# A change to a kernel

A Trainium2 kernel in raw Bass. Each change is traced through the code before it is run; then its result is given, and at the end why.

## The inputs

From the reference program:

~~~python
D_MODEL = 1024
BATCH = 1
SEQ = 256
DEPTH = 2
DEC_BATCH = 8
DEC_SEQ = 8
PAST_LEN = 1024
PAGE_SIZE = 128
N_A_LAYERS = DEPTH // 2
N_B_LAYERS = DEPTH - N_A_LAYERS
H_A = 8
DK_A = D_MODEL // (2 * H_A)
DV_A = D_MODEL // H_A
QK_W = H_A * DK_A
V_W = H_A * DV_A
IN_A_W = 2 * QK_W + 2 * V_W + 2 * H_A
CHUNK = 64
H_B = 8
HD_B = D_MODEL // H_B
QB_W = H_B * HD_B
BLOCK = 256
TOPK = 3
Q_BLOCK = 64
D_FF = 4 * D_MODEL
ALPHA = (2.0 * DEPTH) ** 0.25
BETA = (8.0 * DEPTH) ** -0.25
LN_EPS = 1e-5
F32 = jnp.float32
kernel_name = "yoco_mlstm_moba_decoder_step"
_drawn_inputs = setup_inputs
def setup_inputs(seed: int = 0) -> dict:
    key = jax.random.key(seed)
    ks = jax.random.split(key, 20)
    nrm = jax.random.normal
    n_pages = PAST_LEN // PAGE_SIZE
    n_used = DEC_BATCH * n_pages
    n_pool = (5 * n_used + 3) // 4
    page_table = jax.random.permutation(ks[0], n_pool)[:n_used].reshape(DEC_BATCH, n_pages).astype(jnp.int32)
    x_prompt = nrm(ks[1], (BATCH, SEQ, D_MODEL), F32)
    x_sample = nrm(ks[2], (DEC_BATCH, DEC_SEQ, D_MODEL), F32)
    state_C = 0.5 * nrm(ks[3], (N_A_LAYERS, DEC_BATCH, H_A, DK_A, DV_A), F32)
    state_n = nrm(ks[4], (N_A_LAYERS, DEC_BATCH, H_A, DK_A), F32)
    state_m = nrm(ks[5], (N_A_LAYERS, DEC_BATCH, H_A), F32)
    cache_k = nrm(ks[6], (n_pool, PAGE_SIZE, H_B, HD_B), F32)
    cache_v = nrm(ks[7], (n_pool, PAGE_SIZE, H_B, HD_B), F32)
    in_scale = jnp.concatenate([jnp.ones((2 * QK_W,), F32), jnp.full((V_W,), BETA, F32),
                                jnp.ones((V_W + 2 * H_A,), F32)]) * (D_MODEL ** -0.5)
    w_in_a = nrm(ks[8], (N_A_LAYERS, D_MODEL, IN_A_W), F32) * in_scale
    b_gate_a = jnp.concatenate([0.1 * nrm(ks[9], (N_A_LAYERS, H_A), F32),
                                3.0 + jax.random.uniform(ks[10], (N_A_LAYERS, H_A), F32, 0.0, 3.0)], axis=-1)
    w_out_a = nrm(ks[11], (N_A_LAYERS, V_W, D_MODEL), F32) * (V_W ** -0.5 * BETA)
    w_q_b = nrm(ks[12], (N_B_LAYERS, D_MODEL, QB_W), F32) * (D_MODEL ** -0.5)
    w_out_b = nrm(ks[13], (N_B_LAYERS, QB_W, D_MODEL), F32) * (QB_W ** -0.5 * BETA)
    kv_scale = jnp.concatenate([jnp.ones((QB_W,), F32), jnp.full((QB_W,), BETA, F32)]) * (D_MODEL ** -0.5)
    w_kv = nrm(ks[14], (D_MODEL, 2 * QB_W), F32) * kv_scale
    w_up = nrm(ks[15], (DEPTH, D_MODEL, D_FF), F32) * (D_MODEL ** -0.5)
    w_down = nrm(ks[16], (DEPTH, D_FF, D_MODEL), F32) * (D_FF ** -0.5 * BETA)
    ln_g = 1.0 + 0.02 * nrm(ks[17], (DEPTH, 2, D_MODEL), F32)
    ln_b = 0.02 * nrm(ks[18], (DEPTH, 2, D_MODEL), F32)
    return {"x_prompt": x_prompt, "x_sample": x_sample, "state_C": state_C, "state_n": state_n,
            "state_m": state_m, "cache_k": cache_k, "cache_v": cache_v, "page_table": page_table,
            "w_in_a": w_in_a, "b_gate_a": b_gate_a, "w_out_a": w_out_a, "w_q_b": w_q_b,
            "w_out_b": w_out_b, "w_kv": w_kv, "w_up": w_up, "w_down": w_down,
            "ln_g": ln_g, "ln_b": ln_b}
def setup_inputs(seed=0):
    import zlib
    import numpy as np
    out = dict(_drawn_inputs(seed))
    spreads = {}
    factors = {}
    for name, (base, spread) in spreads.items():
        noise = np.random.default_rng([zlib.crc32(name.encode()), seed]).standard_normal(out[name].shape)
        drawn = base * np.exp(spread * noise) if base else spread * noise
        out[name] = jnp.asarray(drawn.astype(out[name].dtype))
    for name, factor in factors.items():
        out[name] = (out[name] * factor).astype(out[name].dtype)
    return out
~~~

## The kernel

This version passes the check below. Parts that the changes do not touch are left out, as marked.

~~~python
import numpy as np
import concourse.bass as bass
from concourse import mybir
from contextlib import ExitStack
F32 = mybir.dt.float32
F32R = mybir.dt.float32r
I32 = mybir.dt.int32
ALU = mybir.AluOpType
ACT = mybir.ActivationFunctionType
AX = mybir.AxisListType
DM = 1024
# ... lines 12 to 22 stand in the diff
QSCALE = 128.0 ** -0.5
Q_QK, Q_V, Q_O, Q_WOA, Q_MLP0, Q_WK, Q_WV, Q_WQ, Q_WOB, Q_MLP1, N_QUADS = 0, 1, 2, 3, 4, 12, 13, 14, 15, 16, 24
UPS = [Q_MLP0 + 2 * g for g in range(4)] + [Q_MLP1 + 2 * g for g in range(4)]
ACT_QUADS = sorted([Q_QK, Q_V, Q_O, Q_WK, Q_WV, Q_WQ] + UPS)
NT = 8 * N_QUADS
RAW, SPL = 4, 4
SLOPES = [2.0 ** -(h + 1) for h in range(H)]
def constants():
    p = np.arange(128)
    ident = np.eye(128, dtype=np.float32)
# ... lines 33 to 56 left out
    slope = sl[4 * np.arange(2)[None, :] + j[:, None]]
# ... lines 58 to 67 left out
def bcast(ap, axis, n):
    v = ap.unsqueeze(axis)
    shape = list(v.shape)
    shape[axis] = n
# ... lines 72 to 74 left out
        self.eng, self.sem, self.n, self.shift = eng, sem, 0, 0
# ... lines 76 to 79 left out
def evac(t):
    q = t // 8
    mine = q in ACT_QUADS
    before = sum(1 for x in range(q) if (x in ACT_QUADS) == mine)
    return (0 if mine else 1), 8 * before + t % 8 + 1
def build(nc, x_prompt, x_sample, state_C, state_n, state_m, cache_k, cache_v, page_table,
# ... lines 86 to 89 left out
    with ctx:
        at = [nc.sbuf_base + (-nc.sbuf_base) % 64]
        top = nc.sbuf_usable_end
        def put(name, shape, dt=F32, where=at):
            size = 4 * int(np.prod(shape[1:]))
            t = nc.alloc_sbuf_tensor_at(name, shape, dt, offset=where[0])
            where[0] += size + (-size) % 32
            assert where[0] <= top, (name, where[0], top)
            return t
        raw2_at = at[0] + 2 * 8192
        raw = [put(f"raw{i}", [128, 8, 256]) for i in range(RAW)]
# ... lines 101 to 106 stand in the diff
        HH = put("h_hi", [128, NC8, T], F32R)
        HL = put("h_lo", [128, NC8, T], F32R)
        QA = put("q_attn", [128, H, T], F32, qk_at)
# ... lines 110 to 115 stand in the diff
        SQ = put("xx", [128, T])
        base = put("base", [128, 264])
        ident, ones, bmask = base[:, 0:128], base[:, 128:256], base[:, 256:264]
        lnT = put("ln_cols", [128, 64])
        bg = put("b_gate", [40, 1])
        table = put("page_table", [1, NB * PAGES], I32)
        phase_const = [at[0]]
        cat = put("attn_tables", [128, 384 + 1024 + 256 + 2 + 8])
        dist, keys, bias_own = cat[:, 0:384], cat[:, 384:1408], cat[:, 1408:1664]
        slope, nidx = cat[:, 1664:1666], cat[:, 1666:1674]
# ... lines 126 to 128 left out
        phase = at[0]
# ... lines 130 to 137 left out
        WGL = put("wg_lo", [128, 8, 128], F32R, ewk)
# ... lines 139 to 157 left out
        m0 = small[:, 0:8]
        ael = small[:, 8:16]
        mnew = small[:, 16:25]
        atr = put("a_rows", [8, TS], F32, a)
# ... lines 162 to 178 stand in the diff
        var = put("ln_var", [128, T], F32, ln_at)
# ... lines 180 to 200 stand in the diff
        def sem(name):
            return ctx.enter_context(nc.semaphore(name))
        s_raw = [sem(f"raw_loaded{i}") for i in range(RAW)]
        s_hi, s_lo, s_mm = sem("w_hi_split"), sem("w_lo_split"), sem("tile_done")
        s_ev = [sem("act_emptied"), sem("dve_emptied")]
        s_x, s_base, s_ml, s_gw, s_ln, s_n0, s_c0, s_at, s_tab = [
            sem(n) for n in ("x_in", "base_in", "mlstm_in", "gate_w_in", "ln_in", "n0_in", "c0_in", "attn_in", "table_in")]
        s_m0 = sem("m0_in")
        s_xt, s_xh, s_xl, s_xf = sem("x_turned"), sem("x_hi_done"), sem("x_lo_done"), sem("x_copied")
        s_lnt, s_lnc = sem("ln_turned"), sem("ln_copied")
        s_d, s_a, s_p = sem("dve_own"), sem("act_own"), sem("pool_own")
        s_gz, s_gh, s_gl, s_gp = sem("gate_zeroed"), sem("gate_hi"), sem("gate_lo"), sem("gate_done")
        s_gabs, s_gln, s_mt, s_emn, s_wsl, s_ws, s_al, s_aex = [
            sem(n) for n in ("gate_abs", "gate_log", "m_rows", "emn_rows", "ws_log", "ws_rows", "a_log", "a_rows_done")]
        s_colp, s_col = sem("cols_turned"), sem("cols_copied")
        s_bcp, s_bc = sem("pairs_cast"), sem("pairs_used")
        s_vt, s_vc = sem("v_turned"), sem("v_copied")
        s_sp, s_D, s_E, s_W = sem("mS_done"), sem("decay_log"), sem("decay_exp"), sem("weights_done")
        s_emp, s_emc, s_num, s_hg, s_hh, s_hl = [
            sem(n) for n in ("emn_cast", "emn_copied", "num_done", "gated", "h_hi_done", "h_lo_done")]
        s_kt, s_wk, s_km, s_cp, s_cadd, s_np, s_nadd = [
            sem(n) for n in ("k_tokens", "wsk_done", "wsk_masked_done", "c_product", "c_added", "n_product", "n_added")]
        s_cae = sem("c_decayed")
        s_sq = sem("relu_squared")
        s_st, s_lnp, s_var, s_rs, s_t, s_F, s_al2 = [
            sem(n) for n in ("sums_done", "stats_cast", "var_done", "rstd_guess", "centred", "ln_out", "x_scaled")]
        s_tp, s_tc, s_tv = sem("turn_done"), sem("turn_copied"), sem("v_turn_copied")
# ... lines 228 to 245 stand in the diff
        win = w_in_a[0]
        def wsrc(u):
            q, j = u // 4, u % 4
            c = 256 * j
            w, c0 = {Q_QK: (win, 0), Q_V: (win, 1024), Q_O: (win, 2048), Q_WOA: (w_out_a[0], 0),
                     Q_WK: (w_kv, 0), Q_WV: (w_kv, 1024), Q_WQ: (w_q_b[0], 0), Q_WOB: (w_out_b[0], 0)}[q]
            return lhs_k(w[:, c0 + c:c0 + c + 256])
        @block.sync
        def _(sp):
            def load_unit(u, src, more=0):
                if isinstance(more, int) and u < RAW:
                    pass
                else:
                    sp.wait_ge(s_lo, 2 * (u - RAW) + 2 + 2 * more)
                sp.dma_start(raw[u % RAW][:, :, :], src).then_inc(s_raw[u % RAW], 16)
            sp.dma_start(base[:, :], c_base).then_inc(s_base, 16)
            sp.dma_start(VT[:, 0:2, :], x_prompt[0].rearrange("(t p) c -> p t c", p=128)).then_inc(s_x, 16)
# ... lines 263 to 276 left out
            sp.dma_start(table[:, :], page_table.rearrange("b p -> (b p)").unsqueeze(0)).then_inc(s_tab, 16)
# ... lines 278 to 283 left out
            def mlp_loads(first, m):
                with sp.Fori(0, 4) as g:
                    for j in range(4):
                        load_unit(4 * first + j, lhs_k(w_up[m][:, bass.ds(g * 1024 + 256 * j, 256)]), 8 * g)
                    for j in range(4):
                        load_unit(4 * first + 4 + j,
                                  lhs_k(w_down[m][bass.ds(g * 1024, 1024), 256 * j:256 * j + 256]), 8 * g)
            mlp_loads(Q_MLP0, 0)
            for u in range(4 * Q_WK, 4 * Q_WK + 4):
                load_unit(u, wsrc(u))
# ... lines 294 to 330 stand in the diff
            mm = nc.tensor.matmul
            def dense(t, hi, lo, chunk_ready=None, turn=0, ev_shift=0, wait_ev=True):
                if wait_ev and t >= 2:
                    e, n = evac(t - 2)
                    pe.wait_ge(s_ev[e], n + ev_shift)
                pe.wait_ge(s_lo, t + 1 + 16 * turn)
                out = ps[t % 2][:, 0:T]
                for k in range(8):
                    if chunk_ready is not None:
# ... lines 340 to 342 left out
                    last = mm(out, WL[t % SPL][:, k, :], hi[:, k, :], start=False, stop=(k == 7))
                last.then_inc(s_mm, 1)
# ... lines 345 to 350 left out
            for n in range(8):
# ... lines 352 to 354 left out
                bank = ps[2 + n % 2]
# ... lines 356 to 361 left out
            for k in range(8):
# ... lines 363 to 365 left out
                last = mm(ps[5][:, 0:T], WGL[:, k, :], XH[:, k, :], start=False, stop=(k == 7))
# ... lines 367 to 370 left out
            for j in range(4):
                last = nc.tensor.transpose(ps[7][:, 352 + 8 * j:360 + 8 * j], n0[:, 128 * j:128 * j + 128],
# ... lines 373 to 380 left out
            for j in range(4):
                s = sel[:, (8 + j) * 128:(9 + j) * 128]
                mm(ps[7][:, 64 + 64 * j:128 + 64 * j], s, atr[:, :], start=True, stop=True)
                last = mm(ps[7][:, 320 + 8 * j:328 + 8 * j], s, ael, start=True, stop=True)
# ... lines 385 to 430 left out
            def state_step(i):
# ... lines 432 to 446 left out
                if 4 <= i < 8:
                    j = i - 4
                    pe.wait_ge(s_km, j + 1)
                    for half in range(2):
                        bank = ps[6 + half]
                        if j >= 1:
                            pe.wait_ge(s_cadd, 2 * j - 1 + half)
                        for bb in range(4):
                            b = 4 * half + bb
                            for h2 in range(2):
                                h = 2 * j + h2
                                last = mm(bank[64 * h2:64 * h2 + 64, 128 * bb:128 * bb + 128],
# ... lines 459 to 481 left out
            def kv_turn(i):
                n = i % 8
                if i < 8:
                    pe.wait_ge(s_ev[0], evac(8 * Q_WK + n)[1])
                    src = KA[:, n, :]
                else:
                    pe.wait_ge(s_ev[0], evac(8 * Q_WV + n)[1])
                    src = FR[n % 2]
# ... lines 490 to 513 left out
            def p_out(h):
                pe.wait_ge(s_pTc, h + 1)
                pe.wait_ge(s_tv, 8)
                if h >= 1:
                    pe.wait_ge(s_pA, h)
                c = slice(128 * h, 128 * h + 128)
                mm(ps[6][:, 0:256], VT[:, 0, c], PTt[h % 2][:, 0:256], start=True, stop=True)
                mm(ps[6][:, 128:256], VT[:, 1, c], PTt[h % 2][:, 256:384], start=False, stop=True,
                   skip_group_check=True).then_inc(s_pV, 1)
            def p_step(i):
                if 0 <= i - 2 < H:
                    p_out(i - 2)
                if 0 <= i - 1 < H:
                    p_turn(i - 1)
                if 0 <= i < H:
                    p_scores(i)
            for n in range(8):
                dense(8 * Q_WQ + n, XH, XL)
                if n == 0:
# ... lines 533 to 627 stand in the diff
            ln_stats(2)
            mlp(Q_MLP1, 32, 40)
            ln_stats(3)
            for n in range(8):
# ... lines 632 to 634 left out
                turn3(ps[4 + n % 2], X[:, n, :]).then_inc(s_tp, 1)
        @block.scalar
        def _(act):
# ... lines 638 to 738 left out
            def ln(l, last=False):
# ... lines 740 to 742 left out
                for n in range(8):
# ... lines 744 to 746 left out
                    src = LT[(n // 2) % 2][:, n % 2, :]
# ... lines 748 to 813 left out
            def p_copy(h):
# ... lines 815 to 817 left out
                A(PTt[h % 2][:, :], ps[3][:, 0:384], ACT.Copy).then_inc(s_pTc, 1)
            def p_step(i):
                if 0 <= i - 2 < H:
                    act.wait_ge(s_pV, i - 2 + 1)
                    A(AT[:, i - 2, :], ps[6][:, 0:256], ACT.Copy).then_inc(s_pA, 1)
                if 0 <= i - 1 < H:
                    p_copy(i - 1)
                if 0 <= i < H:
                    p_exp(i)
            for n in range(8):
                t = 8 * Q_WQ + n
                A(QA[:, n, :], tile(t), ACT.Copy, scale=QSCALE).then_inc(s_ev[0], 1)
                split(t + 4)
                p_step(n - 1)
                if n == 3:
# ... lines 833 to 884 stand in the diff
            ln(2)
            act.wait_ge(s_al2, 24)
            mlp_last(Q_MLP1)
            ln(3, True)
            ys = y_sample.rearrange("b t c -> (b t) c")
            for n in range(8):
                i = 16 + n
                act.wait_ge(s_tp, i + 1)
                act.wait_ge(s_to[n % 2], 32 * 4 + 32 * (n // 2))
                A(KO[n % 2][:, 0:2, :], ps[4 + n % 2][:, 0:256].rearrange("p (t c) -> p t c", t=2), ACT.Copy)
                A(KO[n % 2][0:64, 2, :], ps[4 + n % 2][0:64, 256:384], ACT.Copy).then_inc(s_tc, 1)
                act.wait_ge(s_tc, 8 + n + 1)
                act.dma_start(y_prompt[0, :, 128 * n:128 * n + 128].rearrange("(t p) d -> p t d", p=128),
                              KO[n % 2][:, 0:2, :]).then_inc(s_to[n % 2], 16)
                act.dma_start(ys[:, 128 * n:128 * n + 128], KO[n % 2][0:64, 2, :]).then_inc(s_to[n % 2], 16)
            for i in range(2):
                act.wait_ge(s_to[i], 32 * 8)
            act.wait_ge(s_out, 16 * outs[0])
        @block.vector
        def _(dve):
# ... lines 905 to 1024 left out
            def residual(t, turn=0, scale=None):
                n = t % 8
                dve.wait_ge(s_mm, t + 1 + 16 * turn)
                if scale is None:
                    ins = V.tensor_tensor(X[:, n, :], X[:, n, :], ps[t % 2][:, 0:T], ALU.add)
                else:
                    ins = V.scalar_tensor_tensor(X[:, n, :], X[:, n, :], scale, ps[t % 2][:, 0:T], ALU.mult, ALU.add)
# ... lines 1032 to 1120 left out
            def p_max(h):
# ... lines 1122 to 1127 left out
                V.tensor_reduce(st[:, 1:2], pl[:, 128:384], AX.X, ALU.max, negate=True).then_inc(s_pmx, 1)
            def p_norm(h):
# ... lines 1130 to 1132 left out
                V.tensor_scalar(pl[:, 0:128], pl[:, 0:128], st[:, 4:5], None, ALU.mult).then_inc(s_pnm, 1)
                V.tensor_scalar(pl[:, 128:384], pl[:, 128:384], st[:, 5:6], None, ALU.mult).then_inc(s_pnm, 1)
            def p_step(i):
                if 0 <= i < H:
                    p_max(i)
                if 0 <= i < H:
                    p_norm(i)
            for n in range(8):
                split(8 * Q_WQ + n + 3)
                if n == 0:
# ... lines 1143 to 1208 stand in the diff
                residual(8 * Q_WOB + n)
                split(8 * Q_WOB + n + 3)
            ln(2)
            with dve.Fori(0, 3) as g:
# ... lines 1213 to 1216 left out
        def _(pool):
            G = nc.gpsimd
            own = Own(pool, s_p)
            def sums(l, q, n):
                pool.wait_ge(s_ev[1], evac(8 * q + n)[1])
# ... lines 1222 to 1230 left out
            def scaled(l):
                for n in range(8):
                    pool.wait_ge(s_F, 8 * l + n + 1)
                    G.tensor_scalar(X[:, n, :], FR[n % 2][:, :], ALPHA, 1.0, ALU.mult, ALU.mult).then_inc(s_al2, 1)
            pool.wait_ge(s_num, H)
            for j in range(4):
                c = C0[:, j, :, :]
                G.tensor_tensor(c, c, bcast(aeP[:, j, :], 2, 128), ALU.mult).then_inc(s_cae, 1)
            def masked(j):
# ... lines 1240 to 1243 left out
                G.tensor_tensor(wsKm[:, :, :], bcast(wsK[0:64, 2, 128 * j:128 * j + 128], 1, NB),
                                bcast(bmask[0:64, :], 2, 128), ALU.mult).then_inc(s_km, 1)
            for n in range(8):
                sums(0, Q_WOA, n)
                if n >= 3 and n < 7:
                    masked(n - 3)
            scaled(0)
# ... lines 1251 to 1256 stand in the diff
            for n in range(8):
                sums(3, N_QUADS - 1, n)
INS = ["x_prompt", "x_sample", "state_C", "state_n", "state_m", "cache_k", "cache_v", "page_table", "w_in_a",
       "b_gate_a", "w_out_a", "w_q_b", "w_out_b", "w_kv", "w_up", "w_down", "ln_g", "ln_b"]
OUTS = [(1, TP, DM), (NB, LS, DM), (1, 1, H, DK, 128), (1, 1, H, DK), (1, 1, H), (1, TP, H, 128), (1, TP, H, 128),
        (1, NB, H, DK, 128), (1, NB, H, DK), (1, NB, H), (NB, LS, H, 128), (NB, LS, H, 128)]
def kernel(**inputs):
# ... lines 1264 to 1269 left out
    for name, a in named.items():
        arrays[f"in_{name}_dram"] = a
        args.append(nc.dram_tensor(f"in_{name}_dram", a.shape, mybir.dt.from_np(a.dtype), kind="ExternalInput").ap())
    for i, shape in enumerate(OUTS):
        args.append(nc.dram_tensor(f"out_{i}_dram", shape, F32, kind="ExternalOutput").ap())
# ... lines 1275 to 1277 left out
~~~

## The check

Each version is built for the chip and then run in the instruction-level simulator with its race detector on. The run must end, and the outputs must be finite and agree with the reference within bounds. A version can fail by a data race, a semaphore race, a deadlock, NaN or inf, wrong values, a read of memory that it has not written, or a refusal by the build. The simulator fills memory that was never written with NaN and refuses most reads of bytes that still belong to an earlier tile.

## Change 1, to the kernel above

~~~diff
--- before.py
+++ after.py
@@ -12,11 +12,13 @@
 NC8 = DM // 128
 TP, TS = 256, 64
 T = TP + TS
+RING = 12
 NB, LS = 8, 8
 H = 8
 DK = 64
 PAGES = 8
 PG = 128
+NPG = NB * PAGES
 BIG = 1.0e30
 ALPHA = 4.0 ** 0.25
 EPS = 1e-5
@@ -101,6 +103,7 @@
         WH = [put(f"w_hi{i}", [128, 8, 128], F32R) for i in range(SPL)]
         WL = [put(f"w_lo{i}", [128, 8, 128], F32R) for i in range(SPL)]
         X = put("x", [128, NC8, T])
+        xh_at = at[0]
         XH = put("x_hi", [128, NC8, T], F32R)
         XL = put("x_lo", [128, NC8, T], F32R)
         qk_at = [at[0]]
@@ -110,6 +113,7 @@
         KA = put("k_attn", [128, H, T], F32, qk_at)
         VT = put("v_tok", [128, 3, DM])
         FR = [put(f"fm{i}", [128, T]) for i in range(2)]
+        fs_at = at[0]
         FS = [put(f"sq{i}", [128, T]) for i in range(2)]
         A1 = put("sum_x", [128, T])
         A2 = put("sum_xx", [128, T])
@@ -162,17 +166,12 @@
         aeP = put("ae_pairs", [128, 4, NB], F32, a)
         nout = put("n_out", [8, 512], F32, a)
         b_ = [phase]
-        low = [phase]
-        b_[0] += 16384
-        raw_at = [raw2_at]
-        Kp = [put(f"k_page{i}", [128, DM], F32, raw_at) for i in range(4)]
+        KT = [put(f"k_turned{i}", [128, H, 256], F32, b_) for i in range(2)]
+        pt_at = [phase]
+        PT = [put(f"probs_turned{i}", [128, 16, 128], F32, pt_at) for i in range(2)]
         vreg = b_[0]
-        Vp = [put(f"v_page{i}", [128, DM], F32, b_) for i in range(4)]
-        pr = [vreg]
-        PL = [put(f"p_logit{i}", [128, 384], F32, pr) for i in range(2)]
-        PTt = [put(f"p_turned{i}", [128, 384], F32, pr) for i in range(2)]
-        pst = put("p_stats", [128, 8 * 8], F32, pr)
-        assert pr[0] <= b_[0]
+        raw_at, xhl_at = [raw2_at], [xh_at]
+        page = [put(f"page{i}", [128, DM], F32, w_) for i, w_ in enumerate([b_] * 4 + [raw_at] * 4 + [xhl_at] * 4)]
         ln_at = [vreg]
         LT = [put(f"ln_t{i}", [128, 2, T], F32, ln_at) for i in range(2)]
         mu = put("ln_mu", [128, T], F32, ln_at)
@@ -180,21 +179,24 @@
         rs = put("ln_rstd", [128, T], F32, ln_at)
         tmp = put("ln_tmp", [128, T], F32, ln_at)
         assert ln_at[0] <= b_[0]
-        b_[0] += 0
-        KT = [put(f"k_turned{i}", [128, H, 256], F32, low) for i in range(2)]
-        L = put("logits", [128, 2, PAGES * PG], F32, b_)
-        on_at = [b_[0] - 8192]
-        ON = put("o_rows", [128, 4, 2, 128], F32, on_at)
-        ko_at = [b_[0]]
-        PT = put("probs_turned", [128, 16, 128], F32, b_)
+        pr, on_at = [b_[0]], [b_[0]]
+        L = [put(f"logits{i}", [128, 2, PAGES * PG], F32, b_) for i in range(2)]
+        PL = [put(f"p_logit{i}", [128, 384], F32, pr) for i in range(2)]
+        PTt = [put(f"p_turned{i}", [128, 384], F32, pr) for i in range(2)]
+        pst = put("p_stats", [128, 8 * 8], F32, pr)
+        ON = []
+        for i in range(2):
+            on_at[0] = b_[0] - 8192 * (2 - i)
+            ON.append(put(f"o_rows{i}", [128, 4, 2, 128], F32, on_at))
+        ko_at = [b_[0] - 8192]
         KO = [put(f"turned{i}", [128, 3, 128], F32, ko_at) for i in range(2)]
-        QZ = put("q_padded", [128, H, 4, 32], F32, b_)
-        PO = put("own_probs", [128, 2, 64], F32, b_)
-        PTo = put("own_turned", [64, 2, 128], F32, b_)
-        sm = put("soft_small", [128, 64], F32, b_)
-        bsum, mxb, pen, nb = sm[:, 0:8], sm[:, 8:16], sm[:, 16:24], sm[:, 24:32]
-        omx, mn, ix, m2, nbo = sm[:, 32:34], sm[:, 34:36], sm[:, 36:38], sm[:, 38:40], sm[:, 40:42]
-        acc, den, rden = sm[:, 42:52], sm[:, 52:54], sm[:, 54:56]
+        free_at = [fs_at]
+        PTo = [put("own_turned1", [64, 2, 128], F32, free_at)]
+        free_at = [fs_at + 4 * T]
+        QZ = [put("q_padded0", [128, H, 4, 32], F32, b_), put("q_padded1", [128, H, 4, 32], F32, free_at)]
+        PTo.insert(0, put("own_turned0", [64, 2, 128], F32, b_))
+        PO = put("own_probs", [128, 2, 2, 64], F32, b_)
+        sm = put("soft_small", [128, 2, 56], F32, b_)
         AT = put("attn_prompt", [128, H, TP], F32, b_)
         AO = put("attn_sample", [128, H, TS], F32, b_)
         ps = [ctx.enter_context(nc.psum_tensor(f"ps{i}", [128, 512], F32)) for i in range(8)]
@@ -228,18 +230,24 @@
         s_to = [sem(f"turn_out{i}") for i in range(2)]
         s_pS, s_pmx, s_pex, s_pnm, s_pT, s_pTc, s_pV, s_pA = [
             sem(n) for n in ("pS_done", "p_max", "p_exp", "p_norm", "p_turn", "p_turn_copied", "p_out", "p_out_copied")]
-        s_k = [sem(f"k_in{i}") for i in range(4)]
-        s_v_ = [sem(f"v_in{i}") for i in range(4)]
-        s_qz, s_ktr, s_sc, s_own, s_Lr, s_sm, s_ex, s_rd = [
-            sem(n) for n in ("q_padded_done", "k_turned_page", "pair_scored", "own_scored", "scores_read", "softmax_bias",
-                             "exp_done", "rden_done")]
+        s_in = [sem(f"page_in{i}") for i in range(RING)]
+        s_used = sem("page_used")
+        s_qz, s_sc, s_own, s_ownr, s_Lr, s_sm, s_ex = [
+            sem(n) for n in ("q_padded_done", "pair_scored", "own_scored", "own_read", "scores_read", "softmax_bias",
+                             "exp_done")]
         s_qzz = sem("q_padded_zeroed")
-        s_kA, s_kD, s_ptt, s_ptc, s_pv, s_on, s_ot, s_ao = [
-            sem(n) for n in ("k_copied_act", "k_copied_dve", "probs_turned_n", "probs_copied", "page_summed",
+        s_kA, s_kD, s_ptt, s_ptc, s_xhp, s_on, s_ot, s_ao = [
+            sem(n) for n in ("k_copied_act", "k_copied_dve", "probs_turned_n", "probs_copied", "x_hi_prompt",
                              "o_scaled", "o_turned", "attn_out")]
         s_nm = sem("new_m")
         s_out = sem("stored")
         s_co, s_po = sem("c_stored"), sem("prompt_state_stored")
+        SCORE_BANK = (4, 7, 5, 6)
+        TURN_BANK = (2, 3, 0, 2)
+        def soft(G):
+            return sm[:, G, 0:8], sm[:, G, 8:10], sm[:, G, 10:20]
+        def page_banks(P):
+            return (2, 3) if P >= 6 and P % 2 else (0, 1)
         block = ctx.enter_context(nc.Block())
         def lhs_k(w):
             return w.rearrange("(k p) n -> p k n", p=128)
@@ -294,37 +302,41 @@
             sp.wait_ge(s_co, 16 * 8)
             sp.wait_ge(s_po, 16 * 4)
             sp.dma_start(cat[:, :], c_attn).then_inc(s_at, 16)
-            for u in range(4 * Q_WV, 4 * Q_WOB + 2):
+            def load_page(cache, g, slot, index):
+                number = sp.value_load(table[0:1, bass.ds(index, 1)] if not isinstance(index, int)
+                                       else table[0:1, index:index + 1], min_val=0, max_val=cache_k.shape[0] - 1)
+                if not isinstance(g, int) or g >= RING:
+                    sp.wait_ge(s_used, g - RING + 1)
+                sp.dma_start(page[slot][:, :], cache[bass.ds(number, 1)].rearrange("a t h d -> (a t) (h d)"))\
+                    .then_inc(s_in[slot], 16)
+            def pages(first, last):
+                g = first
+                while g < last:
+                    cache, off = (cache_k, 0) if g < NPG else (cache_v, NPG)
+                    end = min(last, NPG if g < NPG else 2 * NPG)
+                    rounds = (end - g) // RING
+                    if g % RING == 0 and rounds >= 2:
+                        with sp.Fori(g // RING, g // RING + rounds) as i:
+                            for p in range(RING):
+                                load_page(cache, RING * i + p, p, RING * i + p - off)
+                        g += RING * rounds
+                    else:
+                        load_page(cache, g, g % RING, g - off)
+                        g += 1
+            for u in range(4 * Q_WV, 4 * Q_WV + 4):
                 load_unit(u, wsrc(u))
-            def load_page(cache, dst, loaded, index, freed=None):
-                page = sp.value_load(table[0:1, bass.ds(index, 1)] if not isinstance(index, int)
-                                     else table[0:1, index:index + 1], min_val=0, max_val=cache_k.shape[0] - 1)
-                if freed is not None:
-                    sp.wait_ge(*freed)
-                sp.dma_start(dst[:, :], cache[bass.ds(page, 1)].rearrange("a t h d -> (a t) (h d)"))\
-                    .then_inc(loaded, 16)
-            def k_pages(first, last):
-                with sp.Fori(first // 4, last // 4) as i:
-                    for p in range(4):
-                        load_page(cache_k, Kp[p], s_k[p], 4 * i + p, (s_ktr, 4 * i + p - 3))
-            def v_pages(first, last):
-                with sp.Fori(first // 4, last // 4) as i:
-                    for p in range(4):
-                        load_page(cache_v, Vp[p], s_v_[p], 4 * i + p, (s_pv, 4 * i + p - 3))
             sp.wait_ge(s_tab, 16)
+            sp.wait_ge(s_al2, 16)
+            pages(0, 4)
+            for u in range(4 * Q_WQ, 4 * Q_WOB + 2):
+                load_unit(u, wsrc(u))
             sp.wait_ge(s_lo, 8 * Q_WOB)
-            for p in range(4):
-                load_page(cache_k, Kp[p], s_k[p], p)
-            sp.wait_ge(s_pA, H)
-            for p in range(4):
-                load_page(cache_v, Vp[p], s_v_[p], p)
-            k_pages(4, 36)
-            v_pages(4, 36)
-            k_pages(36, 64)
+            pages(4, 8)
+            sp.wait_ge(s_mm, 8 * Q_WQ + 8)
+            pages(8, 2 * NPG)
             for u in range(4 * Q_WOB + 2, 4 * Q_WOB + 4):
-                sp.wait_ge(s_ktr, 64)
+                sp.wait_ge(s_used, 2 * NPG)
                 load_unit(u, wsrc(u))
-            v_pages(36, 64)
             mlp_loads(Q_MLP1, 1)
         @block.tensor
         def _(pe):
@@ -533,95 +545,115 @@
                     kv_turn(15)
                 p_step(n - 1)
             pe.wait_ge(s_ev[0], evac(8 * Q_WQ + 7)[1])
-            for i in range(7, 10):
-                p_step(i)
-            pe.wait_ge(s_pA, H)
             def turn_page(P):
-                pe.wait_ge(s_k[P % 4], 16 * (P // 4 + 1))
-                if P >= 2:
-                    pe.wait_ge(s_kA, P - 1)
-                    pe.wait_ge(s_kD, P - 1)
+                pe.wait_ge(s_in[P % RING], 16 * (P // RING + 1))
+                left = P if P <= 6 else P - 1
+                if P >= 1:
+                    pe.wait_ge(s_kA, left)
+                    pe.wait_ge(s_kD, left)
+                if P == 7:
+                    pe.wait_ge(s_pmx, H)
                 for h in range(H):
-                    last = nc.tensor.transpose(ps[2 * (P % 2) + h // 4][:, 128 * (h % 4):128 * (h % 4) + 128],
-                                               Kp[P % 4][:, 128 * h:128 * h + 128], ident)
-                last.then_inc(s_ktr, 1)
+                    last = nc.tensor.transpose(ps[page_banks(P)[h // 4]][:, 128 * (h % 4):128 * (h % 4) + 128],
+                                               page[P % RING][:, 128 * h:128 * h + 128], ident)
+                last.then_inc(s_used, 1)
+            def own_scores():
+                pe.wait_ge(s_tv, 8)
+                for G in range(2):
+                    for a_ in range(2):
+                        for j in range(4):
+                            h, c = 4 * a_ + j, 128 * G + 64 * a_
+                            last = mm(ps[7][32 * j:32 * j + 32, c:c + 64],
+                                      QA[:, h, TP + 32 * G:TP + 32 * G + 32], KA[:, h, TP:T], start=True, stop=True,
+                                      skip_group_check=True)
+                last.then_inc(s_own, 1)
             def score_pair(pair):
                 G, bb, r = pair // 16, pair // 4 % 4, pair % 4
                 pe.wait_ge(s_kA, 2 * pair + 2)
                 pe.wait_ge(s_kD, 2 * pair + 2)
+                if pair % 16 == 0:
+                    pe.wait_ge(s_qz, G + 1)
+                if pair == 2:
+                    pe.wait_ge(s_ownr, 1)
+                    pe.wait_ge(s_pA, H)
+                if pair in (16, 18):
+                    pe.wait_ge(s_Lr, 2 + pair - 16)
                 for a_ in range(2):
                     for j in range(4):
-                        last = mm(ps[4 + 2 * a_ + r // 2][32 * j:32 * j + 32, 256 * (r % 2):256 * (r % 2) + 256],
-                                  QZ[:, 4 * a_ + j, bb, :], KT[pair % 2][:, 4 * a_ + j, :],
+                        last = mm(ps[SCORE_BANK[2 * a_ + r // 2]][32 * j:32 * j + 32,
+                                                                  256 * (r % 2):256 * (r % 2) + 256],
+                                  QZ[G][:, 4 * a_ + j, bb, :], KT[pair % 2][:, 4 * a_ + j, :],
                                   start=(bb == 0 and r % 2 == 0), stop=True, skip_group_check=True)
                 last.then_inc(s_sc, 1)
             def probs_turn(G):
-                pe.wait_ge(s_kA, 32 * G + 32)
-                for a_ in range(2):
-                    for j in range(4):
-                        h = 4 * a_ + j
-                        last = mm(ps[0][32 * j:32 * j + 32, 64 * a_:64 * a_ + 64],
-                                  QA[:, h, TP + 32 * G:TP + 32 * G + 32], KA[:, h, TP:T], start=True, stop=True,
-                                  skip_group_check=True)
-                last.then_inc(s_own, 1)
+                pe.wait_ge(s_kA, NPG)
+                pe.wait_ge(s_kD, NPG)
                 pe.wait_ge(s_ex, 10 * G + 2)
                 for a_ in range(2):
-                    last = nc.tensor.transpose(ps[1][0:64, 128 * a_:128 * a_ + 128], PO[:, a_, :], ident)
+                    last = nc.tensor.transpose(ps[1][0:64, 128 * a_:128 * a_ + 128], PO[:, G, a_, :], ident)
                 last.then_inc(s_ptt, 1)
                 for c in range(4):
                     for i in range(4):
                         m = 4 * c + i
                         pe.wait_ge(s_ex, 10 * G + 2 + m // 2 + 1)
-                        if c >= 2 and i == 0:
-                            pe.wait_ge(s_ptc, 5 * G + c)
-                        last = nc.tensor.transpose(ps[4 + c % 2][:, 128 * i:128 * i + 128],
-                                                   L[:, m // 8, 128 * (m % 8):128 * (m % 8) + 128], ident)
+                        if c == 3 and i == 0:
+                            pe.wait_ge(s_ptc, 5 * G + 2)
+                        last = nc.tensor.transpose(ps[TURN_BANK[c]][:, 128 * i:128 * i + 128],
+                                                   L[G][:, m // 8, 128 * (m % 8):128 * (m % 8) + 128], ident)
                     last.then_inc(s_ptt, 1)
-            def values(G):
-                def o(bb, a_, j):
-                    c = 256 * (bb % 2) + 128 * a_
-                    return ps[6 + bb // 2][32 * j:32 * j + 32, c:c + 128]
+            def o_bank(G, bb):
+                return ps[4 + 2 * G + bb // 2]
+            def own_values(G):
                 pe.wait_ge(s_ptc, 5 * G + 1)
+                pe.wait_ge(s_Lr, 6 if G == 0 else 8)
                 for bb in range(4):
                     for a_ in range(2):
                         for j in range(4):
-                            h = 4 * a_ + j
-                            mm(o(bb, a_, j), PTo[:, a_, 32 * j:32 * j + 32], VT[0:64, 2, 128 * h:128 * h + 128],
+                            h, c = 4 * a_ + j, 256 * (bb % 2) + 128 * a_
+                            mm(o_bank(G, bb)[32 * j:32 * j + 32, c:c + 128],
+                               PTo[G][:, a_, 32 * j:32 * j + 32], VT[0:64, 2, 128 * h:128 * h + 128],
                                start=(bb % 2 == 0 and a_ == 0), stop=True, skip_group_check=True)
                 pe.wait_ge(s_ptc, 5 * G + 5)
-                for bb in range(4):
-                    for p in range(PAGES):
-                        P = 32 * G + 8 * bb + p
-                        pe.wait_ge(s_v_[P % 4], 16 * (P // 4 + 1))
-                        for a_ in range(2):
-                            for j in range(4):
-                                h = 4 * a_ + j
-                                last = mm(o(bb, a_, j), PT[:, 8 * a_ + p, 32 * j:32 * j + 32],
-                                          Vp[P % 4][:, 128 * h:128 * h + 128], start=False, stop=True,
-                                          skip_group_check=True)
-                        last.then_inc(s_pv, 1)
+            def page_values(G, bb):
+                for p in range(PAGES):
+                    g = NPG + 32 * G + 8 * bb + p
+                    pe.wait_ge(s_in[g % RING], 16 * (g // RING + 1))
+                    for a_ in range(2):
+                        for j in range(4):
+                            h, c = 4 * a_ + j, 256 * (bb % 2) + 128 * a_
+                            last = mm(o_bank(G, bb)[32 * j:32 * j + 32, c:c + 128],
+                                      PT[G][:, 8 * a_ + p, 32 * j:32 * j + 32],
+                                      page[g % RING][:, 128 * h:128 * h + 128], start=False, stop=True,
+                                      skip_group_check=True)
+                    last.then_inc(s_used, 1)
             def out_turn(G):
                 pe.wait_ge(s_on, G + 1)
                 for bb in range(4):
                     for a_ in range(2):
-                        last = nc.tensor.transpose(
-                            ps[6 + bb // 2][:, 256 * (bb % 2) + 128 * a_:256 * (bb % 2) + 128 * a_ + 128],
-                            ON[:, bb, a_, :], ident)
+                        c = 256 * (bb % 2) + 128 * a_
+                        last = nc.tensor.transpose(o_bank(G, bb)[:, c:c + 128], ON[G][:, bb, a_, :], ident)
                 last.then_inc(s_ot, 1)
+            p_step(7)
+            own_scores()
+            turn_page(0)
+            turn_page(1)
+            p_step(8)
+            turn_page(2)
+            turn_page(3)
+            score_pair(0)
+            p_step(9)
+            for pair in range(2, NPG // 2):
+                turn_page(2 * pair)
+                turn_page(2 * pair + 1)
+                score_pair(pair - 1)
+            score_pair(NPG // 2 - 1)
             for G in range(2):
-                for pair in range(16 * G, 16 * G + 16):
-                    turn_page(2 * pair)
-                    turn_page(2 * pair + 1)
-                    if pair == 16:
+                probs_turn(G)
+                own_values(G)
+                for bb in range(4):
+                    page_values(G, bb)
+                    if G == 1 and bb == 0:
                         out_turn(0)
-                        pe.wait_ge(s_ao, 1)
-                    if pair % 16 == 1:
-                        pe.wait_ge(s_qz, G + 1)
-                    if pair % 16 >= 1:
-                        score_pair(pair - 1)
-                score_pair(16 * G + 15)
-                probs_turn(G)
-                values(G)
             out_turn(1)
             for n in range(8):
                 dense(8 * Q_WOB + n, XH, XL, (lambda k: (s_xl, 24 + k + 1)) if n == 0 else None)
@@ -833,52 +865,72 @@
                     act.wait_ge(s_tv, 8)
                     store(p_v[0].rearrange("(t p) h d -> p t (h d)", p=128), VT[:, 0:2, :])
                     store(s_v_d.rearrange("b t h d -> (b t) (h d)"), VT[0:64, 2, :])
-            for i in range(7, 10):
-                p_step(i)
             def q_lay(G):
-                if G == 0:
-                    act.wait_ge(s_qzz, 1)
-                else:
-                    act.wait_ge(s_sc, 16 * G)
+                act.wait_ge(s_qzz, G + 1)
                 for bb in range(4):
-                    ins = A(QZ[:, :, bb, 8 * bb:8 * bb + 8],
+                    ins = A(QZ[G][:, :, bb, 8 * bb:8 * bb + 8],
                             QA[:, :, TP + 32 * G + 8 * bb:TP + 32 * G + 8 * bb + 8], ACT.Copy)
                 ins.then_inc(s_qz, 1)
             def k_copy(P):
-                act.wait_ge(s_ktr, P + 1)
+                act.wait_ge(s_used, P + 1)
                 if P >= 4:
                     act.wait_ge(s_sc, P // 2 - 1)
                 A(KT[P // 2 % 2][:, 0:4, 128 * (P % 2):128 * (P % 2) + 128],
-                  ps[2 * (P % 2)][:, :].rearrange("p (h t) -> p h t", h=4), ACT.Copy).then_inc(s_kA, 1)
-            def exps(G):
-                act.wait_ge(s_sm, G + 1)
-                for a_ in range(2):
-                    A(PO[:, a_, :], PO[:, a_, :], ACT.Exp, bias=nbo[:, a_:a_ + 1],
-                      accum_out=acc[:, 5 * a_ + 4:5 * a_ + 5]).then_inc(s_ex, 1)
-                for m in range(8):
+                  ps[page_banks(P)[0]][:, :].rearrange("p (h t) -> p h t", h=4), ACT.Copy).then_inc(s_kA, 1)
+            def exp_step(G, i):
+                nb, nbo, acc = soft(G)
+                if i == 0:
+                    act.wait_ge(s_sm, G + 1)
+                if i < 2:
+                    A(PO[:, G, i, :], PO[:, G, i, :], ACT.Exp, bias=nbo[:, i:i + 1],
+                      accum_out=acc[:, 5 * i + 4:5 * i + 5]).then_inc(s_ex, 1)
+                else:
+                    m = i - 2
                     a_, n = m // 4, m % 4
-                    c = L[:, a_, 256 * n:256 * n + 256]
+                    c = L[G][:, a_, 256 * n:256 * n + 256]
                     A(c, c, ACT.Exp, bias=nb[:, m:m + 1], accum_out=acc[:, 5 * a_ + n:5 * a_ + n + 1])\
                         .then_inc(s_ex, 1)
+            def probs_copy(G):
+                act.wait_ge(s_ptt, 5 * G + 1)
+                A(PTo[G][:, :, :], ps[1][0:64, 0:256].rearrange("p (a r) -> p a r", a=2), ACT.Copy).then_inc(s_ptc, 1)
+                for c in range(4):
+                    act.wait_ge(s_ptt, 5 * G + c + 2)
+                    A(PT[G][:, 4 * c:4 * c + 4, :], ps[TURN_BANK[c]][:, :].rearrange("p (m r) -> p m r", m=4),
+                      ACT.Copy).then_inc(s_ptc, 1)
             def out_copy(G):
                 act.wait_ge(s_ot, G + 1)
                 for bb in range(4):
                     b = 4 * G + bb
-                    src = ps[6 + bb // 2][:, 256 * (bb % 2):256 * (bb % 2) + 256]\
+                    src = ps[4 + 2 * G + bb // 2][:, 256 * (bb % 2):256 * (bb % 2) + 256]\
                         .rearrange("p (h r) -> p h r", h=8)[:, :, 8 * bb:8 * bb + 8]
                     ins = A(AO[:, :, 8 * b:8 * b + 8], src, ACT.Copy)
                 ins.then_inc(s_ao, 1)
-            for G in range(2):
-                q_lay(G)
-                for P in range(32 * G, 32 * G + 32):
-                    k_copy(P)
-                    if P == 33:
-                        out_copy(0)
-                exps(G)
+            q_lay(0)
+            p_step(7)
+            k_copy(0)
+            k_copy(1)
+            p_step(8)
+            k_copy(2)
+            k_copy(3)
+            p_step(9)
+            k_copy(4)
+            k_copy(5)
+            q_lay(1)
+            for P in range(6, NPG):
+                k_copy(P)
+                if 41 <= P < 51:
+                    exp_step(0, P - 41)
+            probs_copy(0)
+            for i in range(10):
+                exp_step(1, i)
+            probs_copy(1)
+            out_copy(0)
+            act.wait_ge(s_used, 2 * NPG - 8)
+            for n in range(8):
+                A(XH[:, n, 0:TP], AT[:, n, :], ACT.Copy).then_inc(s_xhp, 1)
             out_copy(1)
             act.wait_ge(s_ao, 2)
             for n in range(8):
-                A(XH[:, n, 0:TP], AT[:, n, :], ACT.Copy)
                 A(XH[:, n, TP:T], AO[:, n, :], ACT.Copy).then_inc(s_xh, 1)
             for n in range(8):
                 split(8 * Q_WOB + n + 4)
@@ -1143,66 +1195,94 @@
                     dve.wait_ge(s_tp, 16)
                     v_copy(7, s_tv, ps[5])
                 p_step(n - 1)
-            for i in range(7, 10):
-                p_step(i)
-            V.memset(QZ[:, :, :, :], 0.0).then_inc(s_qzz, 1)
+            p_step(7)
             def k_copy(P):
-                dve.wait_ge(s_ktr, P + 1)
+                dve.wait_ge(s_used, P + 1)
                 if P >= 4:
                     dve.wait_ge(s_sc, P // 2 - 1)
                 V.tensor_copy(KT[P // 2 % 2][:, 4:8, 128 * (P % 2):128 * (P % 2) + 128],
-                              ps[2 * (P % 2) + 1][:, :].rearrange("p (h t) -> p h t", h=4)).then_inc(s_kD, 1)
-            def softmax(G):
-                dve.wait_ge(s_sc, 16 * G + 16)
-                for c in range(4):
-                    V.tensor_reduce(bsum[:, 2 * c:2 * c + 2], ps[4 + c][:, :].rearrange("p (n k) -> p n k", n=2),
-                                    AX.X, ALU.add)
-                    V.scalar_tensor_tensor(L[:, c // 2, 512 * (c % 2):512 * (c % 2) + 512],
-                                           keys[:, 512 * (c % 2):512 * (c % 2) + 512], slope[:, c // 2:c // 2 + 1],
-                                           ps[4 + c][:, :], ALU.mult, ALU.add)
-                dve.wait_ge(s_own, G + 1)
-                own(V.tensor_tensor(PO[:, :, :].rearrange("p a k -> p (a k)"), ps[0][:, 0:128],
-                                    bias_own[:, 128 * G:128 * G + 128], ALU.add))
+                              ps[page_banks(P)[1]][:, :].rearrange("p (h t) -> p h t", h=4)).then_inc(s_kD, 1)
+            def parts(G):
+                s = sm[:, G, :]
+                return s[:, 22:30], s[:, 30:38], s[:, 38:46], s[:, 46:48], s[:, 48:50], s[:, 50:52], s[:, 52:54]
+            def logits(G, c):
+                bsum = parts(G)[0]
+                bank = ps[SCORE_BANK[c]]
+                V.tensor_reduce(bsum[:, 2 * c:2 * c + 2], bank[:, :].rearrange("p (n k) -> p n k", n=2),
+                                AX.X, ALU.add)
+                V.scalar_tensor_tensor(L[G][:, c // 2, 512 * (c % 2):512 * (c % 2) + 512],
+                                       keys[:, 512 * (c % 2):512 * (c % 2) + 512], slope[:, c // 2:c // 2 + 1],
+                                       bank[:, :], ALU.mult, ALU.add).then_inc(s_Lr, 1)
+            def block_max(G):
+                _, mxb, _, omx, _, _, _ = parts(G)
+                dve.wait_ge(s_Lr, 4 * G + 4)
+                V.tensor_reduce(mxb, L[G][:, :, :].rearrange("p a (n k) -> p (a n) k", n=4), AX.X, ALU.max)
+                own(V.tensor_reduce(omx, PO[:, G, :, :], AX.X, ALU.max))
+            def left_out(G):
+                bsum, _, pen, _, mn, ix, _ = parts(G)
                 an_ = "p (a n) -> p a n"
-                V.tensor_reduce(mxb, L[:, :, :].rearrange("p a (n k) -> p (a n) k", n=4), AX.X, ALU.max)
-                V.tensor_reduce(omx, PO[:, :, :], AX.X, ALU.max)
                 own(V.tensor_reduce(mn, bsum.rearrange(an_, a=2), AX.X, ALU.min))
                 own(V.tensor_tensor(pen.rearrange(an_, a=2), bsum.rearrange(an_, a=2), bcast(mn, 2, 4), ALU.is_le))
                 own(V.tensor_tensor(pen, pen, nidx, ALU.mult))
                 own(V.tensor_reduce(ix, pen.rearrange(an_, a=2), AX.X, ALU.max))
                 own(V.tensor_tensor(pen.rearrange(an_, a=2), nidx.rearrange(an_, a=2), bcast(ix, 2, 4), ALU.is_equal))
                 own(V.tensor_scalar(pen, pen, -BIG, None, ALU.mult))
+            def biases(G):
+                _, mxb, pen, omx, _, _, m2 = parts(G)
+                nb, nbo, _ = soft(G)
+                an_ = "p (a n) -> p a n"
                 own(V.tensor_tensor(mxb, mxb, pen, ALU.add))
                 own(V.tensor_reduce(m2, mxb.rearrange(an_, a=2), AX.X, ALU.max))
                 own(V.tensor_tensor(m2, m2, omx, ALU.max))
                 V.tensor_scalar(nbo, m2, -1.0, None, ALU.mult)
                 V.tensor_tensor(nb.rearrange(an_, a=2), pen.rearrange(an_, a=2), bcast(m2, 2, 4), ALU.subtract)\
                     .then_inc(s_sm, 1)
-                if G == 0:
-                    for i in range(2):
-                        dve.wait_ge(s_to[i], 32 * 4)
-                dve.wait_ge(s_ptt, 5 * G + 1)
-                V.tensor_copy(PTo[:, :, :], ps[1][0:64, 0:256].rearrange("p (a r) -> p a r", a=2)).then_inc(s_ptc, 1)
-                for c in range(4):
-                    dve.wait_ge(s_ptt, 5 * G + c + 2)
-                    V.tensor_copy(PT[:, 4 * c:4 * c + 4, :], ps[4 + c % 2][:, :].rearrange("p (m r) -> p m r", m=4))\
-                        .then_inc(s_ptc, 1)
-                own(V.tensor_reduce(den, acc.rearrange("p (a n) -> p a n", a=2), AX.X, ALU.add))
+            def scale_out(G):
+                den, rden = sm[:, G, 20:22], sm[:, G, 54:56]
+                dve.wait_ge(s_ex, 10 * G + 10)
+                own(V.tensor_reduce(den, soft(G)[2].rearrange("p (a n) -> p a n", a=2), AX.X, ALU.add))
                 own(V.reciprocal(rden, den))
-                dve.wait_ge(s_pv, 32 * G + 32)
+                dve.wait_ge(s_used, NPG + 32 * G + 32)
                 for c in range(4):
                     bb, a_ = 2 * (c // 2), c % 2
-                    ins = V.tensor_scalar(ON[:, bb:bb + 2, a_, :],
-                                          ps[6 + c // 2][:, :].rearrange("p (b a d) -> p b a d", b=2, a=2)[:, :, a_, :],
+                    ins = V.tensor_scalar(ON[G][:, bb:bb + 2, a_, :],
+                                          ps[4 + 2 * G + c // 2][:, :]
+                                          .rearrange("p (b a d) -> p b a d", b=2, a=2)[:, :, a_, :],
                                           rden[:, a_:a_ + 1], None, ALU.mult)
                 ins.then_inc(s_on, 1)
-            for G in range(2):
-                for P in range(32 * G, 32 * G + 32):
-                    k_copy(P)
-                softmax(G)
+            dve.wait_ge(s_own, 1)
+            V.tensor_tensor(PO[:, :, :, :].rearrange("p g a k -> p (g a k)"), ps[7][:, 0:256], bias_own, ALU.add)\
+                .then_inc(s_ownr, 1)
+            dve.wait_ge(s_ownr, 1)
+            for P in range(NPG):
+                k_copy(P)
+                if P == 33:
+                    dve.wait_ge(s_sc, 16)
+                    logits(0, 0)
+                    logits(0, 2)
+                elif P == 35:
+                    logits(0, 1)
+                    logits(0, 3)
+                elif P == 37:
+                    block_max(0)
+                elif P == 39:
+                    left_out(0)
+                    biases(0)
+            for i in range(2):
+                dve.wait_ge(s_to[i], 32 * 4)
+            dve.wait_ge(s_sc, 32)
+            for c in (0, 2, 1, 3):
+                logits(1, c)
+            block_max(1)
+            left_out(1)
+            biases(1)
+            scale_out(0)
+            for n in range(8):
+                dve.wait_ge(s_xhp, n + 1)
+                V.tensor_tensor(XL[:, n, 0:TP], AT[:, n, :], XH[:, n, 0:TP].bitcast(F32), ALU.subtract)
+            scale_out(1)
             for n in range(8):
                 dve.wait_ge(s_xh, 8 * 3 + n + 1)
-                V.tensor_tensor(XL[:, n, 0:TP], AT[:, n, :], XH[:, n, 0:TP].bitcast(F32), ALU.subtract)
                 V.tensor_tensor(XL[:, n, TP:T], AO[:, n, :], XH[:, n, TP:T].bitcast(F32), ALU.subtract)\
                     .then_inc(s_xl, 1)
             for n in range(8):
@@ -1251,6 +1331,8 @@
             for n in range(8):
                 sums(1, Q_WK - 1, n)
             scaled(1)
+            for G2 in range(2):
+                G.memset(QZ[G2][:, :, :, :], 0.0).then_inc(s_qzz, 1)
             for n in range(8):
                 sums(2, Q_WOB, n)
             scaled(2)
~~~

### Trace

**1. The hunks in order.**
- Constants: `RING = 12`, `NPG = 64`.
- `xh_at` and `fs_at` mark the starts of XH and FS.
- Layout: KT and PT at `phase`; `page` slots 0-3 after KT, 4-7 over raw2/raw3, 8-11 over XH/XL; `L[0]`, `L[1]`; PL/PTt/pst in L[0]; KO in L[1]; ON[G] in L[G]; PTo[1] and QZ[1] over FS/A1/A2/SQ; PO and `sm` doubled.
- Semaphores: `s_in[12]`, `s_used`, `s_ownr`, `s_xhp`. Helpers: bank maps.
- Sync: one page ring of 128 loads.
- Tensor: own scores in ps[7], a skewed prologue, `page_banks`, values per G.
- Scalar: exps interleaved at P 41-50, probs copies, XH in two parts.
- Vector: logits split, softmax in parts, XL in two parts.
- Pool: memset of both QZ.

**2. Space in bytes.** raw 32768, WH+WL 32768, X/XH/XL 30720, HH/HL 20480, VT 12288, FR 2560, FS 2560, A1/A2/SQ 3840, base 1056, ln 256, bg 32, table 256, cat 6720: 146304. New phase: KT 16384, pages 16384, L 16384, QZ0 4096, PTo0 1024, PO 1024, sm 448, AT 8192, AO 2048: 65984. Sum 212288 plus the base. 208 KiB is 212992, leaving 704. The old phase was 65280, so growth is 704. Lines 126-128, `sbuf_base` and the exact usable end are not printed, so the total stays open but tight.

**3. Overlays.** QZ[1] starts at `fs_at + 1280` and takes 4096 bytes: FS1, A1, A2 and 256 bytes of SQ. Could the memset hit live sums? Pool first runs `scaled(1)`, waiting `s_F` up to 16, which follows the stats. The next use, `sums(2, Q_WOB, n)`, waits for WOB evacuations, after the PE's last QZ read. PTo[1] fills 1024 of FS0's 1280 bytes; ACT writes it long after `s_qzz`. QZ[0] keeps its offset, phase+49152, but its memset is now not ordered behind SP's `wait_ge(s_co, 16 * 8)`. Whether an mLSTM buffer with a pending store lies there is in left-out lines 139-157; no printed line shows a conflict.

**4. Page ring.** `pages(0,4)` waits `s_al2` 16, so LT's ln(1) readers are finished, and SP has passed `s_co` and `s_po`. PL and PTt no longer live there. Slots 4-7 wait `s_lo` 8*Q_WOB; WOB's first two units sit in raw0/raw1. Slots 8-11 wait `s_mm` 8*14+8 = 120, the last WQ matmul. `pages(8,128)`: 8-11 singly, Fori(1,5) covers 12-59, 60-63 singly; V 64-71 singly, Fori(6,10) covers 72-119, then 120-127. Indices `g - off` are 0..63 in each cache. Load 12 waits `s_used` 1, load 127 waits 116. Each slot has its own semaphore and its next load follows use, so `16 * (g // RING + 1)` names one load.

**5. Turn banks.** Pages 0-6 use banks 0/1 with `left = P`; page 7 takes 2/3 with left 6 and `s_pmx` 8. Does ps[3] still hold p_turn(7)? kA >= 6 means ACT passed `k_copy(5)`, after `p_copy(7)` in `p_step(8)`. Page 8 waits for 7 copies, so page 6 is out of banks 0/1. No two engines meet in a bank.

**6. Prologue deadlock?** PE: p_step(7), own, turn 0, 1, p_step(8), turn 2, 3, score 0, p_step(9). ACT: q_lay(0), p_step(7), copies 0, 1, p_step(8), 2, 3, p_step(9), 4, 5. DVE: p_step(7), PO, then copies. turn_page(1) needs kA 1 and kD 1, both reachable; p_out(6) needs pTc 7 from ACT's p_step(7); k_copy(4) needs `s_sc` 1, which score 0 gives before p_out(7). The queues line up.

**7. Scores.** SCORE_BANK puts pairs with r 0/1 in 4 and 5, r 2/3 in 7 and 6. Pair 2 enters 7 and 6 after `s_ownr` and `s_pA` 8. Pair 16 needs `s_Lr` 2 (banks 4, 5), pair 18 needs 4 (7, 6). DVE at P=33 waits `s_sc` 16, issued after turn 33. turn_page(35) needs kD 34, already given by k_copy(33). The start flag at r even, bb 0 clears bits for the bank and quadrant; r=1 then overwrites its clear columns and later pairs add, as the Trainium skill's PSUM page describes for `has_written`. Own scores are single matmuls on disjoint columns, whose data later starts do not clear.

**8. Softmax.** Columns of `sm`: nb 0-7, nbo 8-9, acc 10-19, den 20-21, bsum 22-29, mxb 30-37, pen 38-45, omx 46-47, mn 48-49, ix 50-51, m2 52-53, rden 54-55. None overlap, and each unpacking of `parts(G)` takes seven. Same-engine reads need completion (the Trainium skill's Vector page): L is read after `dve.wait_ge(s_Lr, 4 * G + 4)`, and bsum's reduces precede those increments. exp_step(0,0) at P=41 needs biases(0) after P=39; turn 41 needs only kD 40. logits(0) may overwrite PTt: `s_sc` 16 follows p_out(7). logits(1) over KO waits `s_to` 128.

**9. Values.** PT shares KT; probs_turn waits kA and kD 64 and follows all scores. Bank 2 is reused at c=3 after `s_ptc` 5G+2, the c=0 copy. Output banks 4/5 for G=0 wait `s_Lr` 6, since logits(1) runs in order 0, 2, 1, 3; banks 6/7 wait 8. ON[0] over L[0] waits `s_used` 96, ON[1] waits 128; both come after the transposes of L. out_turn(0) waits `s_on` 1, whose DVE path needs `s_used` 96, already reached before page_values(1,0). ACT does probs_copy(1) before out_copy(0), matching PE.

**10. XH/XL.** ACT waits `s_used` 120. The last slot 8-11 loads are g = 116-119, used at 117-120; 120-127 go to slots 0-7. XL's prompt part follows `s_xhp`; `s_xl` comes after both parts on in-order DVE. raw2/raw3 reload after `s_used` 128. Banks 0/1 for WOB follow `s_ptc` 10.

**11. Forecast.** No printed line fails. Open points are the tight space, QZ[0]'s early memset against unseen mLSTM buffers, and more value loads on SP, about which the Trainium skill does not say. The riskiest new access is XH written over ring slots 8-11, closed by `act.wait_ge(s_used, 2 * NPG - 8)`. A pass is forecast.

Verdict before the run: it passes the check (chance of passing: 70 in 100).

### Result

The version failed with a data race.

~~~text
RaceCondition: Single-core race (core 0)
READ(q_attn_66) without proper synchronization with prior op WRITE(q_attn_66) which is Activation instruction #398, but this READ is only synchronized with Activation instructions through #397.
Prior Instruction I-7315 : ACT Activation wait:S[tile_done]>=120 out=[dt.float32@q_attn_66_set+2240:[[2560, 128], [1, 320]]] in=[dt.float32@ps1_set:[[512, 128], [1, 320]], 0, 0.08838834764831845, 0] func=ActivationFunctionType.Copy  update:S[act_emptied]++1
Current Instruction I-7327 : ACT Activation wait:S[q_padded_zeroed]>=1 out=[dt.float32@q_padded0_151_set:[[1024, 128], [128, 8], [1, 8]]] in=[dt.float32@q_attn_66_set+256:[[2560, 128], [320, 8], [1, 8]], 0, 1, 0] func=ActivationFunctionType.Copy 
~~~

## Trying a fix

In the message, Activation #398 (I-7315) writes `q_attn` at +2240, which is 7 x 320: `QA[:, 7, :]`, the last WQ evacuation, with its increment of `act_emptied`. I-7327 is the first copy of `q_lay(0)`; it reads columns 256-263 of all eight heads, having waited only for `q_padded_zeroed`, and is ordered through #397. Before the change, `p_step(7)` to `p_step(9)` stood in front: their waits for Tensor work followed PE's own wait for that evacuation. The hunk that puts `q_lay(0)` before `p_step(7)` lost that order. Queue order on ACT does not prove the write complete. The repair supplies ACT's wait for `evac(8 * Q_WQ + 7)[1]`, the count PE already uses. Placed before `q_lay(0)`, it keeps the new order; `q_lay(1)` comes later and is covered too.

~~~diff
--- before.py
+++ after.py
@@ -906,4 +906,5 @@
                     ins = A(AO[:, :, 8 * b:8 * b + 8], src, ACT.Copy)
                 ins.then_inc(s_ao, 1)
+            act.wait_ge(s_ev[0], evac(8 * Q_WQ + 7)[1])
             q_lay(0)
             p_step(7)
~~~

The wait counts the increment of the very write named in the message, so every head of `QA` has landed before `q_lay(0)` reads it. The increment comes from an earlier ACT instruction, so the wait adds no deadlock and no space. PE relies on the same count already. The remaining risk is a later race in the reordered attention, through page slots, bank reuse or the shared buffers, which this stop could have hidden. Chance of passing: 76 in 100.

The patched version passed the check.

The run confirms the ordering fault and bears out that no further fault shows in the check; it was not run on a chip. The added line cures the race at the price of one wait and keeps the hoisted call. `q_lay(0)` could also follow `p_step(7)`, whose `act.wait_ge(s_pV, i - 2 + 1)` reaches 6 only after Tensor's wait on that evacuation, but that takes back part of the hoist.

## Why change 1 failed

The rule shows in the message: on Scalar, queue order does not make an earlier write on the same engine count as ordered; a wait or an explicit drain has to prove it complete. Tensor's wait before `p_step(7)` once carried that order to Scalar.

Harm on a chip is unclear. The Vector page named in step 8 measures stale same-engine reads, a ScalarE accumulator case among them, but says one intervening DVE op removes it. `p_step(6)` puts Scalar instructions between the write and the read here.

The trace in hindsight. Step 6 is right about deadlock but left the fault out. It lists "ACT: q_lay(0), p_step(7), copies 0, 1" and asks only whether the queues can deadlock. No step asked who writes QA before `q_lay(0)` reads it. Step 8 quoted the rule that was needed, "Same-engine reads need completion", and applied it only to Vector's L and bsum.

The removed lines `for i in range(7, 10):` and `p_step(i)` before `def q_lay(G):` showed which waits no longer precede the read. In the loop, `p_step(n - 1)` at n = 7 is `p_step(6)`, whose printed wait is `s_pV` 5. Tensor's wait on the last `s_ev[0]` comes only after its own loop, so no Tensor signal before it can cover the write.

Step 11 named XH over ring slots 8-11 as the riskiest access and missed this one; the patched version passed with that access unchanged. Its sentence "No printed line fails" is false: the early `q_lay(0)` call, with the single wait in `q_lay`, fails. The byte sums of step 2 (146304, 65984, 704) and the `s_used` values of step 4 recount correctly.

To carry over. When a change moves a read earlier in one engine's queue, list the waits it now precedes. For each operand, whichever engine writes it, the reading engine included, find the semaphore wait, direct or through another engine, or the explicit drain, that proves the write complete.
